# A change to a kernel

A Trainium2 kernel in raw Bass. Each change is traced through the code before it is run; then its result is given, and at the end why.

## The inputs

From the reference program:

~~~python
D_MODEL = 1024
BATCH = 1
SEQ = 512
DEPTH = 2
DEC_BATCH = 1
DEC_SEQ = 256
PAST_LEN = 128
N_MIXERS = 2
N_A = (DEPTH + 1) // 2
N_B = DEPTH // 2
CHUNK = 64
EPS = 1e-6
MLSTM_HEADS = 4
MLSTM_QK = D_MODEL // 2
MLSTM_V = D_MODEL
MLSTM_DK = MLSTM_QK // MLSTM_HEADS
MLSTM_DV = MLSTM_V // MLSTM_HEADS
MLSTM_IN = 2 * MLSTM_QK + 2 * MLSTM_V + 4 * MLSTM_HEADS
M_INIT = -1e30
GLA_HEADS = 4
GLA_K = D_MODEL // 2
GLA_V = D_MODEL
GLA_DK = GLA_K // GLA_HEADS
GLA_DV = GLA_V // GLA_HEADS
GLA_RANK = 16
GLA_TAU = 16.0
GLA_IN = 2 * GLA_K + 2 * GLA_V + 2 * GLA_RANK
D_FF = ((8 * D_MODEL // 3 + 255) // 256) * 256
kernel_name = "bidir_mlstm_gla_hybrid_encoder"
_drawn_inputs = setup_inputs
def setup_inputs(seed: int = 0) -> dict:
    key = jax.random.key(seed)
    ks = jax.random.split(key, 20)
    f32 = jnp.float32
    nrm = lambda k, s, sc: jax.random.normal(k, s, f32) * sc
    gate_offset = jnp.repeat(jnp.array([0.0, 3.0, 0.0, 3.0], f32), MLSTM_HEADS)
    return {
        "x_prompt": nrm(ks[0], (BATCH, SEQ, D_MODEL), 1.0),
        "x_sample": nrm(ks[1], (DEC_BATCH, DEC_SEQ, D_MODEL), 1.0),
        "norm_mix_g": 1.0 + nrm(ks[2], (DEPTH, D_MODEL), 0.02),
        "norm_ffn_g": 1.0 + nrm(ks[3], (DEPTH, D_MODEL), 0.02),
        "norm_final_g": 1.0 + nrm(ks[4], (D_MODEL,), 0.02),
        "mlstm_w_in": nrm(ks[5], (N_A, D_MODEL, MLSTM_IN), D_MODEL ** -0.5),
        "mlstm_b_gate": gate_offset + nrm(ks[6], (N_A, 4 * MLSTM_HEADS), 0.1),
        "mlstm_head_g": 1.0 + nrm(ks[7], (N_A, MLSTM_V), 0.02),
        "mlstm_w_out": nrm(ks[8], (N_A, MLSTM_V, D_MODEL), MLSTM_V ** -0.5),
        "gla_w_in": nrm(ks[9], (N_B, D_MODEL, GLA_IN), D_MODEL ** -0.5),
        "gla_w_a2": nrm(ks[10], (N_B, 2, GLA_RANK, GLA_K), GLA_RANK ** -0.5),
        "gla_b_a": nrm(ks[11], (N_B, 2, GLA_K), 0.1),
        "gla_head_g": 1.0 + nrm(ks[12], (N_B, GLA_V), 0.02),
        "gla_w_out": nrm(ks[13], (N_B, GLA_V, D_MODEL), GLA_V ** -0.5),
        "ffn_w_gu": nrm(ks[14], (DEPTH, D_MODEL, 2 * D_FF), D_MODEL ** -0.5),
        "ffn_w_down": nrm(ks[15], (DEPTH, D_FF, D_MODEL), D_FF ** -0.5),
    }
def setup_inputs(seed=0):
    import zlib
    import numpy as np
    out = dict(_drawn_inputs(seed))
    spreads = {}
    factors = {'norm_ffn_g': 2.774,
     'norm_final_g': 2.872,
     'mlstm_head_g': 3.997,
     'gla_b_a': 2.954,
     'gla_head_g': 6.312}
    for name, (base, spread) in spreads.items():
        noise = np.random.default_rng([zlib.crc32(name.encode()), seed]).standard_normal(out[name].shape)
        drawn = base * np.exp(spread * noise) if base else spread * noise
        out[name] = __import__('jax').numpy.asarray(drawn.astype(out[name].dtype))
    for name, factor in factors.items():
        out[name] = (out[name] * factor).astype(out[name].dtype)
    return out
~~~

## The kernel

This version passes the check below. Parts that the changes do not touch are left out, as marked.

~~~python
from contextlib import ExitStack
import concourse.bass as bass
from concourse import mybir
F32 = mybir.dt.float32
F32R = mybir.dt.float32r
ALU = mybir.AluOpType
ACT = mybir.ActivationFunctionType
P = 128
SEQS = (512, 256)
T = sum(SEQS)
HT = T // 2
TT = T // P
D = 1024
KC = D // P
NH = 4
DK = 128
DV = 256
QK = NH * DK
DFF = 2816
W = 256
EPS = 1e-6
M_INIT = -1e30
GLA_TAU = 16.0
RANK = 16
PIVOT = P // 2 - 1
BLOCKS = (8, 8, 6)
PAIRS = 25
# ... lines 28 to 34 stand in the diff
LAST_T = (3, 3, 3, 3, 5, 5)
OUTS = [(0, 0), (0, 1), (0, 2), (0, 3), (1, 3), (1, 2), (1, 1), (1, 0), (0, 4), (0, 5), (1, 5), (1, 4)]
TURN_AT, SCORES_AT = (4, 6), 7
OUT_BANKS = [6 + i % 2 for i in range(12 * NH)]
GATE_BANK = 4
MAXIMA_AT = (1, 4, 8)
MAXIMA_BANKS = [(7, 6, 5)] + [(5, 5, 5)] * (NH - 1)
# ... lines 42 to 46 left out
KEY_BANK = (7, 3)
# ... lines 48 to 61 left out
def build(nc, x_prompt, x_sample, norm_mix_g, norm_ffn_g, norm_final_g,
# ... lines 63 to 65 left out
    w_in = [w[0].rearrange("(k p) n -> p k n", p=P) for w in (mlstm_w_in, gla_w_in)]
# ... lines 67 to 69 left out
    with ExitStack() as ctx:
        def sb(name, shape, dt=F32, to=ctx):
            return to.enter_context(nc.sbuf_tensor(name, shape, dt))
        def sem(name):
            return ctx.enter_context(nc.semaphore(name))
# ... lines 75 to 80 left out
        xT = sb("xT", [P, KC, T])
# ... lines 82 to 91 left out
        raw, w_hi, w_lo = zip(slot_0, slot_1)
        decay, hs_m = (decay_0, decay_1), (hs_m0, hs_m1)
        x_keep = nc.dram_tensor("x_keep", [P, KC, T], F32).ap()
        ht = sb("ht", [P, 4, HT])
# ... lines 96 to 100 left out
        rstd = sb("rstd", [P, 2, HT])
        sq_sum = sb("sq_sum", [P, 2, HT])
# ... lines 103 to 107 left out
        ones = sb("ones", [P, P])
        ident = sb("ident", [P, P])
        with ExitStack() as r:
            vec_rows = sb("vec_rows", [64, P], F32, r)
            cols = sb("cols", [P, TT, 100], F32, r)
            gate_raw = sb("gate_raw", [P, KC, 2 * RANK], F32, r)
        w_a2 = sb("w_a2", [96, 2, QK], F32R)
        vec = sb("vec", [P, 64])
        gate_bias = sb("gate_bias", [P, 1])
# ... lines 117 to 119 left out
        eps_col = sb("eps_col", [P, 1])
        x_sq = sb("x_sq", [P, TT])
        rms = sb("rms", [P, 2, TT])
# ... lines 123 to 125 left out
        h_hi = sb("h_hi", [P, KC, T], F32R)
        h_lo = sb("h_lo", [P, KC, T], F32R)
        state = sb("state", [P, 2, DV])
        hs_g = [sb("hs_g0", [P, TT, DV]), hs_g1]
# ... lines 130 to 132 left out
        HV = 2 * T + TT * (DV + 1)
        HR = -(-HV // 4) * 4
        with ExitStack() as r:
            xs = sb("xs", [P, TT, D], F32, r)
# ... lines 137 to 142 left out
        with ExitStack() as r:
            g_hi = sb("g_hi", [P, KC, P], F32R, r)
            g_lo = sb("g_lo", [P, KC, P], F32R, r)
            with ExitStack() as r2:
                g_pre = sb("g_pre", [100, T], F32, r2)
                g_soft = sb("g_soft", [100, T], F32, r2)
                g_log = sb("g_log", [64, T], F32, r2)
                g_cum = sb("g_cum", [64, T], F32, r2)
                g_cols = sb("g_cols", [P, T], F32, r2)
            with ExitStack() as r2:
                sg = sb("sg", [P, 4, HT], F32, r2)
                at = sb("at", [P, 4, HT], F32, r2)
                w_a2_raw = sb("w_a2_raw", [96, 2, QK], F32, r2)
        o_gate = sb("o_gate", [P, KC, T])
        bank = [ctx.enter_context(nc.psum_tensor(f"bank{i}", [P, 512], F32)) for i in range(8)]
        q_of = [qkv[:, h, 0:T] for h in range(NH)]
        k_of = [qkv[:, h, T:2 * T] for h in range(NH)]
        v_all = qkv[:, :, 2 * T:HV].rearrange("p h (t n) -> p h t n", t=TT)
        y_hi = [y_parts[:, c // 2, (c % 2) * T:(c % 2 + 1) * T] for c in range(KC)]
        y_lo = [y_parts[:, c // 2, (2 + c % 2) * T:(3 + c % 2) * T] for c in range(KC)]
# ... lines 163 to 169 stand in the diff
        y_stored = sem("y_stored")
        x_kept = sem("x_kept")
        x_back = [sem(f"x_back{i}") for i in range(4)]
        consts = sem("consts")
        vec_t, vec_ready = sem("vec_t"), sem("vec_ready")
# ... lines 175 to 181 stand in the diff
        ht_ready, hi_ready, lo_ready = sem("ht_ready"), sem("hi_ready"), sem("lo_ready")
        gw_zero, gw_hi, gw_lo = sem("gw_zero"), sem("gw_hi"), sem("gw_lo")
        gate_mm, gate_rows = sem("gate_mm"), sem("gate_rows")
        gate_act, gate_dve = sem("gate_act"), sem("gate_dve")
        cols_t, cols_ready = sem("cols_t"), sem("cols_ready")
        v_ones = sem("v_ones")
        a_hi_done, a_ready = sem("a_hi_done"), sem("a_ready")
        st_ready, cm_ready, exp_done, mask_done, p_ready = (
            sem("st_ready"), sem("cm_ready"), sem("exp_done"), sem("mask_done"), sem("p_ready"))
        pv_ready, den_step, fin_done = sem("pv_ready"), sem("den_step"), sem("fin_done")
# ... lines 192 to 197 left out
        a_mm, a_taken, a_masked, a_summed = sem("a_mm"), sem("a_taken"), sem("a_masked"), sem("a_summed")
        a2_zero, a2_split, rows_hi = sem("a2_zero"), sem("a2_split"), sem("rows_hi")
        kt_ready, kt_taken, u_ready, first_state, state_step = (
            sem("kt_ready"), sem("kt_taken"), sem("u_ready"), sem("first_state"), sem("state_step"))
        o_mm = sem("o_mm")
        gate_done = sem("gate_done")
        fin_scaled, last_sq, tok_sum, rms_done, rms_inv, fin_t = (
            sem("fin_scaled"), sem("last_sq"), sem("tok_sum"), sem("rms_done"), sem("rms_inv"), sem("fin_t"))
        fin_copied = [sem(f"fin_copied{i}") for i in range(2)]
        halves = [slice(0, HT), slice(HT, T)]
# ... lines 208 to 233 stand in the diff
                sp.dma_start(gate_bias[at_p:at_p + 4, :],
                             mlstm_b_gate[0, c:c + 4].rearrange("(p a) -> p a", a=1)).then_inc(bias_loaded, 16)
            def keep_x(L):
                sp.wait_ge(ht_ready, NORM_S[2 * L] + 16)
                sp.dma_start(x_keep[:, :, :], xT[:, :, :]).then_inc(x_kept, 16)
            def bring_x(n):
                sp.dma_start(xT[:, 2 * n:2 * n + 2, :], x_keep[:, 2 * n:2 * n + 2, :]).then_inc(x_back[n], 16)
            def load_gate(L, h):
                n = 2 * (PAIRS * L + PO) + h
                sp.wait_ge(w_lo_ready, n if h else n - 1)
# ... lines 244 to 302 left out
        def _(pe):
            def mm(out, lhsT, rhs, start, stop):
                return nc.tensor.matmul(out, lhsT, rhs, start=start, stop=stop)
            def side_by_side(groups, parts, half, kdim, before=None, k_from=0, k_end=True):
                r_hi, r_lo = parts
                lasts = []
                for k in range(k_from, kdim):
                    if before is not None:
                        before(k)
                    r0, r1 = r_hi(k)[:, halves[half]], r_lo(k)[:, halves[half]]
                    end = k == kdim - 1 and k_end
                    for out, wh, wl in groups:
                        mm(out, wh(k), r0, k == 0, False)
                        mm(out, wh(k), r1, False, False)
                        last = mm(out, wl(k), r0, False, end)
                        if end:
                            lasts.append(last)
                return lasts
            h_of = (lambda k: h_hi[:, k, :]), (lambda k: h_lo[:, k, :])
            y_of = (lambda k: y_hi[k]), (lambda k: y_lo[k])
            a_of = (lambda k: a_hi[:, k, :]), (lambda k: a_lo[:, k, :])
            def tile_begin(q, s):
                pe.wait_ge(w_lo_ready, 2 * q + s + 1)
                pe.wait_ge(taken[s], 4 * q)
            def of_tile(s, g):
                cs = slice(g % 2 * P, (g % 2 + 1) * P)
                return bank[4 * s + g][:, 0:HT], lambda k: w_hi[s][:, k, cs], lambda k: w_lo[s][:, k, cs]
            def tile_group(s, g, parts, kdim, before=None):
                last, = side_by_side([of_tile(s, g)], parts, g // 2, kdim, before)
                last.then_inc(mm_done[s], 1)
            def tile_seq(q, s, parts, kdim, before=(None,) * 4, hook=None):
                hook = hook or {}
                tile_begin(q, s)
                for g in range(4):
                    tile_group(s, g, parts, kdim, before[g])
# ... lines 338 to 347 stand in the diff
                    pe.wait_ge(lo_ready, NORM_S[e] + 8 * half + k + 1)
                return before
# ... lines 350 to 374 stand in the diff
                return before
            def first_out(L, g, k0, k1):
                for last in side_by_side([of_tile(0, g)], y_of, g // 2, k1, y_before(L, g // 2), k0, k1 == KC):
                    last.then_inc(mm_done[0], 1)
            def gate_filler(q0):
                at = [0]
                def fill(n):
                    for _ in range(n):
                        unit, step = divmod(at[0], 3 * KC)
                        h, g = divmod(unit, 4)
                        k, part = divmod(step, 3)
                        if step == 0:
# ... lines 387 to 390 left out
                            else:
                                before = unit - 1
                                pe.wait_ge(taken[before // 4 % 2], 4 * (q0 + PO + before // 8) + before % 4 + 1)
                        cs = slice(g % 2 * P, (g % 2 + 1) * P)
# ... lines 395 to 486 left out
            def gla(q0):
# ... lines 488 to 604 left out
                pe.wait_ge(taken[1], 4 * (q0 + POUT))
                pe.wait_ge(a_taken, 3 * NH)
                return lambda g: turn(NH - 1, g, 4 + g)
# ... lines 608 to 643 stand in the diff
                    pe.wait_ge(a2_split, 2)
                    pe.wait_ge(taken[0], 4 * (q0 + PK) + 4)
                    logit(0, 0, 0, 3)
                    pe.wait_ge(taken[1], 4 * (q0 + PK) + 4)
                    logit(0, 0, 1, 7)
                for i in range(2):
                    for s in range(2):
                        tile_begin(i + q0 + PVAL, s)
                        for t in range(TT):
                            out = bank[4 * s + t // 2][:, (t % 2) * W:(t % 2 + 1) * W]
                            ts = slice(t * P, (t + 1) * P)
                            for k in range(KC):
                                mm(out, h_hi[:, k, ts], w_hi[s][:, k, :], k == 0, False)
                                mm(out, h_lo[:, k, ts], w_hi[s][:, k, :], False, False)
                                last = mm(out, h_hi[:, k, ts], w_lo[s][:, k, :], False, k == KC - 1)
# ... lines 659 to 718 left out
                        def before(k):
                            pe.wait_ge(a_ready, f0 + 4 * (k // 2) + 2 * half + k % 2 + 1)
# ... lines 721 to 736 left out
            for half in range(2):
# ... lines 738 to 747 left out
                for t in range(3 * half, 3 * half + 3):
                    for hf in range(2):
# ... lines 750 to 755 left out
                        for c in range(4):
                            last = nc.tensor.transpose(bank[1 + n % 4][:, c * P:(c + 1) * P],
# ... lines 758 to 760 left out
        def _(act):
            def split(q, s, wait=True):
                act.wait_ge(raw_loaded[s], 16 * (q + 1))
                if wait:
                    act.wait_ge(mm_done[s], 4 * q)
                nc.scalar.copy(w_hi[s][:, :, :], raw[s][:, :, :]).then_inc(w_hi_ready, 1)
            def split_gate(L, h):
                n = PAIRS * L + PO
                act.wait_ge(raw_loaded[h % 2], 16 * (n + h // 2 + 1))
                act.wait_ge(mm_done[(h + 1) % 2 if h else 0], 4 * (n + (h + 1) // 2))
                nc.scalar.copy(w_hi[0][:, :, :], raw[0][:, :, :]).then_inc(w_hi_ready, 1)
            def take_gate(L, u):
                h, g = divmod(u, 4)
# ... lines 774 to 780 stand in the diff
            def high(s, out):
                act.wait_ge(ht_ready, s + 1)
                nc.scalar.copy(out, ht[:, s % 4, :]).then_inc(hi_ready, 1)
            def log_exp_table():
                nc.scalar.preload_act_table_set("natural_log_exp_and_others")
            def norm_rstd(e, half):
                act.wait_ge(ss_done, 2 * e + half + 1)
                nc.scalar.activation(rstd[:, half, :], bank[3 * half][:, 0:HT], ACT.Ln,
                                     bias=eps_col[:, 0:1], scale=1.0 / D).then_inc(ln_done, 1)
                act.wait_ge(ln_done, 2 * e + half + 1)
                nc.scalar.activation(rstd[:, half, :], rstd[:, half, :], ACT.Exp, scale=-0.5).then_inc(rstd_done, 1)
            def norm_high(e, half, chunks=range(KC)):
# ... lines 793 to 798 stand in the diff
                norm_rstd(e, 1)
                norm_high(e, 1)
            def y_high(L, h, g):
                high(Y_S[L] + 4 * h + g, y_hi[2 * h + g % 2][:, halves[g // 2]])
            def take(q, s, g, b=None):
                act.wait_ge(mm_done[s], 4 * q + (g + 1))
                return bank[4 * s + g if b is None else b][:, 0:HT]
            def head_norm(h, hs, order, taken):
                for n, t in enumerate(order):
# ... lines 808 to 810 left out
                    nc.scalar.activation(junk[:, :], hs[:, t, :], ACT.Square,
                                         accum_out=head_sq[:, h % 2, t:t + 1]).then_inc(hsq_done, 1)
                act.wait_ge(hsq_done, TT * (h + 1))
                nc.scalar.activation(head_rstd[:, h % 2, :], head_sq[:, h % 2, :], ACT.Ln,
                                     bias=eps_col[:, 0:1], scale=1.0 / DV).then_inc(hln_done, 1)
                act.wait_ge(hln_done, h + 1)
                nc.scalar.activation(head_rstd[:, h % 2, :], head_rstd[:, h % 2, :], ACT.Exp,
                                     scale=-0.5).then_inc(hrstd_done, 1)
# ... lines 819 to 821 left out
            def mlstm():
# ... lines 823 to 842 left out
                for h in range(NH):
# ... lines 844 to 855 left out
                    else:
                        act.wait_ge(mm_done[1], 4 * POUT)
# ... lines 858 to 869 stand in the diff
                    order = (3, 2, 1, 0, 5, 4)
                    head_norm(h, hs_m[h % 2], order,
# ... lines 872 to 875 left out
            def softplus(h, d, out):
                n = 2 * h + d
                act.wait_ge(z_abs, n + 1)
                nc.scalar.activation(out, out, ACT.Exp).then_inc(z_exp, 1)
# ... lines 880 to 897 left out
            def gla():
# ... lines 899 to 936 left out
                for h in range(NH):
# ... lines 938 to 969 left out
                    else:
# ... lines 971 to 977 left out
                        act.wait_ge(mm_done[1], 4 * (PAIRS + POUT))
                        split(PAIRS + POUT, 0)
                        gate_function(1, h)
                        output_norm(h, 1)
                        output_norm(h, 2)
# ... lines 983 to 1015 stand in the diff
                            h = 2 * s + g % 2
                            src = take(q, s, g)
                            dst = (k_of if kind else q_of)[h][:, halves[g // 2]]
                            ins = nc.scalar.mul(dst, src, 1.0 if kind else float(DK) ** -0.5)
                            ins.then_inc(taken[s], 1)
                            if s == 1 and g == 0:
# ... lines 1022 to 1043 stand in the diff
                split(q0 + PVAL, 1)
                take_values(0, 0)
                split(q0 + PVAL + 1, 0)
                take_values(0, 1)
                split(q0 + PVAL + 1, 1)
                if L == 1:
                    exponentials(0, 0)
                    softplus(0, 1, ht[:, 2:4, :])
# ... lines 1052 to 1108 left out
        def _(dve):
            V = nc.vector
            def split(q, s):
                dve.wait_ge(w_hi_ready, 2 * q + s + 1)
                V.tensor_tensor(w_lo[s][:, :, :], raw[s][:, :, :], w_hi[s][:, :, :].bitcast(F32),
                                ALU.subtract).then_inc(w_lo_ready, 1)
# ... lines 1115 to 1121 left out
            def norm_half(e, half, chunks=range(KC)):
                dve.wait_ge(rstd_done, 2 * e + half + 1)
                for c in chunks:
                    s = NORM_S[e] + 8 * half + c
                    ring(s)
                    V.scalar_tensor_tensor(out=ht[:, s % 4, :], in0=xT[:, c, halves[half]], scalar=gain[e][:, c:c + 1],
                                           in1=rstd[:, half, :], op0=ALU.mult, op1=ALU.mult).then_inc(ht_ready, 1)
# ... lines 1129 to 1267 left out
            def gla():
# ... lines 1269 to 1343 left out
                split(PAIRS + POUT, 1)
            V.memset(ones[:, :], 1.0).then_inc(consts, 1)
            V.memset(eps_col[:, :], EPS).then_inc(consts, 1)
            dve.wait_ge(consts, 4)
            V.tensor_tensor(sel[:, :], ident[0:100, 0:36], ident[0:100, 64:100], ALU.add)
# ... lines 1349 to 1389 stand in the diff
                    dve.wait_ge(rows_hi, half + 3)
                    V.tensor_tensor(dst[64:96, :], src[64:96, :], dst[64:96, :].bitcast(F32), ALU.subtract
                                    ).then_inc(gate_rows, 1)
            for L in range(2):
# ... lines 1394 to 1405 stand in the diff
                    dve.wait_ge(gate_act, 3)
                    step(V.scalar_tensor_tensor(out=g_log[0:36, :], in0=g_pre[64:100, :], scalar=0.0,
                                                in1=g_soft[64:100, :], op0=ALU.min, op1=ALU.subtract))
                    dve.wait_ge(gate_dve, 1)
                    for p in (slice(0, 36), slice(32, 36)):
                        for n_s, (a, b) in enumerate(((0, SEQS[0]), (SEQS[0], T))):
                            ts = slice(a, b) if p.start == 0 else slice(b - 1, a - 1 if a else None, -1)
                            step(V.tensor_tensor_scan(g_cum[p, ts], ones[p, 0:1].to_broadcast([p.stop - p.start, b - a]),
                                                      g_log[p, ts], 0.0, ALU.mult, ALU.add))
                        dve.wait_ge(gate_dve, 3 if p.start == 0 else 5)
# ... lines 1416 to 1418 left out
                    for p in (slice(0, 36), slice(32, 36)):
                        for a, b in ((0, SEQS[0]), (SEQS[0], T)):
                            ts = slice(a, b) if p.start == 0 else slice(b - 1, a - 1 if a else None, -1)
                            step(V.tensor_tensor_scan(g_soft[p, ts], ones[p, 0:1].to_broadcast([p.stop - p.start, b - a]),
                                                      g_cols[p, ts], M_INIT, ALU.mult, ALU.max))
                        dve.wait_ge(gate_dve, 8 if p.start == 0 else 10)
                    step(V.tensor_tensor(g_log[0:36, :], g_cum[0:36, :], g_soft[0:36, :], ALU.add))
                    V.memset(rows_m[32:64, :].bitcast(mybir.dt.uint32), 0).then_inc(rows_hi, 1)
                    dve.wait_ge(rows_hi, 1)
                    V.tensor_copy(rows_m[0:36, :], g_soft[0:36, :]).then_inc(rows_hi, 1)
# ... lines 1429 to 1434 stand in the diff
                    log_gates(0, d, flat[:, 0:T], flat[:, T:2 * T], b0_sum[:, d, :])
                    pivots(0, d, b0_sum[:, d, :])
                if L == 1:
                    logits(0, 0, (3, 7), [ht[:, 0, :], ht[:, 1, :]])
# ... lines 1439 to 1542 left out
        def _(pool):
# ... lines 1544 to 1557 left out
            def norm_low(e, half):
                for c in range(KC):
                    low(NORM_S[e] + 8 * half + c, h_lo[:, c, halves[half]], h_hi[:, c, halves[half]])
# ... lines 1561 to 1575 left out
            def causal(ap, d, tiles, done):
                sign = 1 if d == 0 else -1
                pat = [[sign, P]] if tiles == 1 else [[0, tiles], [sign, P]]
                G.affine_select(out=ap, in_=ap, pattern=pat, compare_op=ALU.is_ge, fill=0.0, base=0,
                                channel_multiplier=-sign).then_inc(done, 1)
            def mlstm():
                def masks(h, piece):
                    for k, (d, j) in enumerate(PIECES[piece]):
# ... lines 1584 to 1589 stand in the diff
                    if h + 1 < NH:
                        masks(h + 1, 0)
                        masks(h + 1, 1)
# ... lines 1593 to 1598 stand in the diff
                        y_low(0, h - 1, 2)
                        y_low(0, h - 1, 3)
                for g in range(4):
                    y_low(0, NH - 1, g)
            def gla():
                def scale_qk(h, d):
                    for i, (part, of) in enumerate(((qe, q_of), (ke, k_of))[:2 if h else 1]):
                        pool.wait_ge(e_ready, 6 * h + 3 * d + i + 2)
                        p = part[:, h % 2, d, :]
                        G.tensor_tensor(p, p, of[h], ALU.mult).then_inc(qk_ready, 1)
# ... lines 1609 to 1626 left out
            G.memset(ident[:, :], 0.0).then_inc(sq_mul, 1)
            pool.wait_ge(sq_mul, 1)
            G.affine_select(out=ident[:, :], in_=ident[:, :], compare_op=ALU.not_equal, fill=1.0, base=0,
                            pattern=[[-1, P]], channel_multiplier=1).then_inc(consts, 1)
            G.memset(gate_bias[:, :], 0.0).then_inc(consts, 1)
            G.memset(den[:, :], 0.0).then_inc(a_ready, 4)
# ... lines 1633 to 1640 stand in the diff
                squares(q0 + POUT, 2 * L + 1)
                for b, nb in enumerate(BLOCKS):
                    with pool.Fori(0, nb // 2) as i:
                        q = i + q0 + PGU[b]
                        f = i + (FFP * L + sum(BLOCKS[:b]) // 2)
                        for g in range(4):
                            c = bass.ds(i * 2 + g % 2, 1)
                            hs = halves[g // 2]
                            src = at[:, g:g + 1, :]
# ... lines 1650 to 1678 left out
~~~

## The check

Each version is built for the chip and then run in the instruction-level simulator with its race detector on. The run must end, and the outputs must be finite and agree with the reference within bounds. A version can fail by a data race, a semaphore race, a deadlock, NaN or inf, wrong values, a read of memory that it has not written, or a refusal by the build. The simulator fills memory that was never written with NaN and refuses most reads of bytes that still belong to an earlier tile.

## Change 1, to the kernel above

~~~diff
--- before.py
+++ after.py
@@ -28,7 +28,7 @@
 PQ, PK, PVAL, PO, POUT = 0, 1, 2, 4, 6
 PGU, PDN = (8, 14, 20), (12, 18, 23)
 FFP = sum(BLOCKS) // 2
-X_BANK = [(1, 2, 3, 4, 5, 6, 7, 1), (5, 6, 7, 2, 3, 5, 6, 7)]
+RING = (2, 3, 5, 6)
 NORM_S = (0, 32, 48, 80)
 Y_S = (16, 64)
 FIRST_T = (0, 0, 0, 0, 4, 4)
@@ -163,7 +163,8 @@
         gain = [vec[:, 8 * e:8 * e + 8] for e in range(5)]
         head_g = [vec[:, 40:48], vec[:, 48:56]]
         b_a = vec[:, 56:64]
-        x_loaded = [sem(f"x_loaded{t}") for t in range(TT)]
+        x_loaded = [sem(f"x_loaded{i}") for i in range(4)]
+        first_raw, first_hi, first_lo = sem("first_raw"), sem("first_hi"), sem("first_lo")
         vec_loaded, bias_loaded, a2_loaded = sem("vec_loaded"), sem("bias_loaded"), sem("a2_loaded")
         gate_w_loaded = sem("gate_w_loaded")
         raw_loaded = [sem(f"raw_loaded{s}") for s in range(2)]
@@ -175,7 +176,7 @@
         w_hi_ready, w_lo_ready = sem("w_hi_ready"), sem("w_lo_ready")
         mm_done = [sem(f"mm_done{s}") for s in range(2)]
         taken = [sem(f"taken{s}") for s in range(2)]
-        x_t, x_taken = sem("x_t"), sem("x_taken")
+        x_t, rcol_done, gate_scaled, o_scaled = sem("x_t"), sem("rcol_done"), sem("gate_scaled"), sem("o_scaled")
         x_sq_done, x_diag = sem("x_sq_done"), sem("x_diag")
         sq_mul, sq_acc = sem("sq_mul"), sem("sq_acc")
         ss_done, ln_done, rstd_done = sem("ss_done"), sem("ln_done"), sem("rstd_done")
@@ -208,26 +209,21 @@
         block = ctx.enter_context(nc.Block())
         @block.sync
         def _(sp):
-            def load_x(t):
-                src = x_prompt[0, t * P:(t + 1) * P, :] if t < 4 else x_sample[0, (t - 4) * P:(t - 3) * P, :]
-                sp.dma_start(xs[:, t, :], src).then_inc(x_loaded[t], 16)
-            load_x(0)
-            load_x(1)
-            load_x(2)
-            srcs = [norm_mix_g[0], norm_ffn_g[0], norm_mix_g[1], norm_ffn_g[1], norm_final_g,
-                    mlstm_head_g[0], gla_head_g[0]]
-            for i, src in enumerate(srcs):
-                sp.dma_start(vec_rows[8 * i:8 * i + 8, :], src.rearrange("(c p) -> c p", p=P)).then_inc(vec_loaded, 16)
-            sp.dma_start(vec_rows[56:64, :], gla_b_a[0].rearrange("d (h p) -> (d h) p", p=P)).then_inc(vec_loaded, 16)
+            def load_x(half, part):
+                cs = slice(512 * part, 512 * (part + 1))
+                for t in range(3 * half, 3 * half + 3):
+                    src = x_prompt[0, t * P:(t + 1) * P, cs] if t < 4 else x_sample[0, (t - 4) * P:(t - 3) * P, cs]
+                    sp.dma_start(xs[:, t, cs], src).then_inc(x_loaded[2 * half + part], 16)
             def load_w(q, s, src, wait=True):
                 if wait:
                     sp.wait_ge(w_lo_ready, 2 * q + s - 1)
                 sp.dma_start(raw[s][:, 0:src.shape[1], :], src).then_inc(raw_loaded[s], 16)
-            sp.dma_start(gate_raw[:, :, 0:16], w_in[0][:, :, 3072:3088]).then_inc(gate_w_loaded, 16)
-            load_w(0, 0, w_in[0][:, :, 0:W], wait=False)
-            load_x(3)
-            load_x(4)
-            load_x(5)
+            load_x(0, 0)
+            sp.dma_start(raw[0][:, 0:4, :], w_in[0][:, 0:4, 0:W]).then_inc(first_raw, 16)
+            load_x(0, 1)
+            sp.dma_start(raw[0][:, 4:8, :], w_in[0][:, 4:8, 0:W]).then_inc(raw_loaded[0], 16)
+            load_x(1, 0)
+            load_x(1, 1)
             load_w(0, 1, w_in[0][:, :, W:2 * W], wait=False)
             sp.wait_ge(consts, 4)
             for at_p, c in ((0, 0), (32, 8), (64, 4), (96, 12)):
@@ -338,10 +334,7 @@
                     if g in hook:
                         hook[g]()
             def sum_squares(e, half):
-                if e == 0:
-                    pe.wait_ge(x_diag, 3 * (half + 1))
-                else:
-                    pe.wait_ge(sq_acc, 16 * e - 2 + 2 * half)
+                pe.wait_ge(sq_acc, 16 * e - 2 + 2 * half)
                 mm(bank[3 * half][:, 0:HT], ones[:, :], sq_sum[:, half, :], True, True).then_inc(ss_done, 1)
             def parts_of(e, half):
                 def before(k):
@@ -350,25 +343,62 @@
             pe.wait_ge(consts, 4)
             pe.wait_ge(vec_loaded, 16 * 8)
             nc.tensor.transpose(bank[7][:, 0:64], vec_rows[:, :], ident[0:64, 0:64]).then_inc(vec_t, 1)
-            def x_chunks(half):
+            def x_chunk(i):
+                half, c = divmod(i, 8)
+                pe.wait_ge(x_loaded[2 * half + c // 4], 48)
+                if i >= 4:
+                    pe.wait_ge(ht_ready, i - 3)
+                    pe.wait_ge(hi_ready, i - 3)
                 for t in range(3):
-                    pe.wait_ge(x_loaded[3 * half + t], 16)
-                for c in range(KC):
-                    j = 8 * half + c
-                    if j == 6:
+                    last = nc.tensor.transpose(bank[RING[i % 4]][:, t * P:(t + 1) * P],
+                                               xs[:, 3 * half + t, c * P:(c + 1) * P], ident[:, :])
+                last.then_inc(x_t, 1)
+            def spread_rstd(half):
+                pe.wait_ge(x_diag, 3 * (half + 1))
+                if half:
+                    pe.wait_ge(rstd_done, 1)
+                mm(bank[7][:, 0:HT], ones[:, :], sq_sum[:, half, :], True, True).then_inc(ss_done, 1)
+            def opening():
+                def gates(half):
+                    return bank[4 + half][:, 0:HT], lambda k: g_hi[:, k, :], lambda k: g_lo[:, k, :]
+                def before_0(k):
+                    if k:
+                        for i in {1: (4,), 2: (5,), 3: (6,), 4: (7,), 5: (8, 9), 6: (10, 11), 7: (12, 13)}[k]:
+                            x_chunk(i)
+                    if k == 7:
                         pe.wait_ge(vec_ready, 1)
-                    if j == 7:
-                        pe.wait_ge(x_taken, 1)
-                    if half:
-                        pe.wait_ge(x_taken, max(8, j - 4))
-                    for t in range(3):
-                        last = nc.tensor.transpose(bank[X_BANK[half][c]][:, t * P:(t + 1) * P],
-                                                   xs[:, 3 * half + t, c * P:(c + 1) * P], ident[:, :])
-                    last.then_inc(x_t, 1)
-                    if j == 3:
-                        sum_squares(0, 0)
-            x_chunks(0)
-            x_chunks(1)
+                        spread_rstd(0)
+                    if k == 4:
+                        pe.wait_ge(w_lo_ready, 1)
+                    pe.wait_ge(lo_ready, k + 1)
+                def before_1(k):
+                    if k == 3:
+                        spread_rstd(1)
+                    pe.wait_ge(lo_ready, 8 + k + 1)
+                for i in range(4):
+                    x_chunk(i)
+                pe.wait_ge(gw_lo, 2)
+                pe.wait_ge(first_lo, 1)
+                lasts = side_by_side([of_tile(0, 0), of_tile(0, 1), gates(0)], h_of, 0, KC, before_0)
+                lasts[2].then_inc(gate_mm, 1)
+                for last in lasts[:2]:
+                    last.then_inc(mm_done[0], 1)
+                pe.wait_ge(gate_scaled, 1)
+                x_chunk(14)
+                x_chunk(15)
+                tile_begin(0, 1)
+                tile_group(1, 0, h_of, KC)
+                pe.wait_ge(ht_ready, 16)
+                pe.wait_ge(hi_ready, 16)
+                lasts = side_by_side([of_tile(0, 2), of_tile(0, 3), gates(1)], h_of, 1, KC, before_1)
+                lasts[2].then_inc(gate_mm, 1)
+                for last in lasts[:2]:
+                    last.then_inc(mm_done[0], 1)
+                pe.wait_ge(gate_scaled, 2)
+                tile_group(1, 1, h_of, KC)
+                tile_group(1, 2, h_of, KC)
+                pe.wait_ge(rstd_done, 2)
+                tile_group(1, 3, h_of, KC)
             def y_before(L, half):
                 def before(k):
                     pe.wait_ge(lo_ready, Y_S[L] + 4 * (k // 2) + 2 * half + k % 2 + 1)
@@ -608,36 +638,26 @@
             for L in range(2):
                 q0 = PAIRS * L
                 e = 2 * L
-                pe.wait_ge(gw_lo, L + 2)
-                def gates_and(half, gs=()):
+                def gates_and(half, gs):
                     gates = (bank[4 + half][:, 0:HT], lambda k: g_hi[:, k, :], lambda k: g_lo[:, k, :])
-                    of_half = parts_of(e, half)
-                    def before(k):
-                        if L == 0 and half == 0 and k == 2:
-                            pe.wait_ge(x_taken, 13)
-                            sum_squares(0, 1)
-                        of_half(k)
-                    lasts = side_by_side([gates] + [of_tile(0, g) for g in gs], h_of, half, KC, before)
+                    lasts = side_by_side([gates] + [of_tile(0, g) for g in gs], h_of, half, KC, parts_of(e, half))
                     lasts[0].then_inc(gate_mm, 1)
                     for last in lasts[1:]:
                         last.then_inc(mm_done[0], 1)
-                tile_begin(q0, 0)
                 if L == 0:
-                    pe.wait_ge(x_taken, 8)
-                    pe.wait_ge(ln_done, 1)
-                gates_and(0, (0, 1))
-                if L == 1:
+                    opening()
+                else:
+                    pe.wait_ge(gw_lo, 3)
+                    tile_begin(q0, 0)
+                    gates_and(0, (0, 1))
                     sum_squares(e, 1)
-                tile_begin(q0, 1)
-                pe.wait_ge(gate_rows, 2 * L + 1)
-                tile_group(1, 0, h_of, KC)
-                if L == 0:
-                    pe.wait_ge(x_taken, 16)
-                    pe.wait_ge(ln_done, 2)
-                gates_and(1, (2, 3))
-                pe.wait_ge(gate_rows, 2 * L + 2)
-                for g in range(1, 4):
-                    tile_group(1, g, h_of, KC)
+                    tile_begin(q0, 1)
+                    pe.wait_ge(gate_rows, 3)
+                    tile_group(1, 0, h_of, KC)
+                    gates_and(1, (2, 3))
+                    pe.wait_ge(gate_rows, 4)
+                    for g in range(1, 4):
+                        tile_group(1, g, h_of, KC)
                 for s in range(2):
                     tile_seq(q0 + PK, s, h_of, KC)
                 if L == 1:
@@ -774,7 +794,10 @@
                 src = take(PAIRS * L + PO + h // 2, h % 2, g, GATE_BANK)
                 nc.scalar.copy(o_gate[:, 2 * h + g % 2, halves[g // 2]], src).then_inc(taken[h % 2], 1)
             def gate_function(L, h):
-                act.wait_ge(taken[h % 2], 4 * (PAIRS * L + PO + h // 2 + 1))
+                if L:
+                    act.wait_ge(taken[h % 2], 4 * (PAIRS + PO + h // 2 + 1))
+                else:
+                    act.wait_ge(o_scaled, 2 * (h + 1))
                 o = o_gate[:, 2 * h:2 * h + 2, :]
                 nc.scalar.activation(o, o, ACT.Silu if L else ACT.Sigmoid).then_inc(gate_done, 1)
                 log_exp_table()
@@ -793,6 +816,7 @@
                 for c in chunks:
                     high(NORM_S[e] + 8 * half + c, h_hi[:, c, halves[half]])
             def norm(e, q):
+                log_exp_table()
                 norm_rstd(e, 0)
                 norm_high(e, 0)
                 split(q, 1)
@@ -858,12 +882,12 @@
                         split(POUT, 0)
                         y_high(0, h - 1, 0)
                         y_high(0, h - 1, 1)
-                    gate_function(0, h)
                     if more:
                         decays(h + 1, 2)
                     if h:
                         y_high(0, h - 1, 2)
                         y_high(0, h - 1, 3)
+                    gate_function(0, h)
                     if more:
                         take_gate(0, 4 * h + 4)
                         take_gate(0, 4 * h + 5)
@@ -983,33 +1007,77 @@
                 split(PAIRS + POUT, 1)
                 for g in range(4):
                     y_high(1, NH - 1, g)
-            def input_squares(half):
-                for t in range(3 * half, 3 * half + 3):
-                    act.wait_ge(x_loaded[t], 16)
-                    if t:
-                        act.wait_ge(x_sq_done, t)
-                    nc.scalar.activation(w_hi[1][:, 0:D // W, :], xs[:, t, :].rearrange("p (k n) -> p k n", n=W),
-                                         ACT.Square, accum_out=x_sq[:, t:t + 1]).then_inc(x_sq_done, 1)
+            for i, src in enumerate([norm_mix_g[0], None, norm_ffn_g[0], norm_mix_g[1], norm_ffn_g[1], norm_final_g,
+                                     mlstm_head_g[0], gla_head_g[0], gla_b_a[0]]):
+                if i == 1:
+                    act.dma_start(gate_raw[:, :, 0:16], w_in[0][:, :, 3072:3088]).then_inc(gate_w_loaded, 16)
+                    continue
+                e = i - (i > 1)
+                src = src.rearrange("(c p) -> c p", p=P) if i < 8 else src.rearrange("d (h p) -> (d h) p", p=P)
+                act.dma_start(vec_rows[8 * e:8 * e + 8, :], src).then_inc(vec_loaded, 16)
+            def x_high(i):
+                half, c = divmod(i, 8)
+                act.wait_ge(x_t, i + 1)
+                nc.scalar.mul(h_hi[:, c, halves[half]], bank[RING[i % 4]][:, 0:HT], gain[0][:, c:c + 1]
+                              ).then_inc(hi_ready, 1)
+            def input_square(t):
+                junk_x = o_gate[:, :, :].rearrange("p k n -> p (k n)")[:, t * D:(t + 1) * D]
+                act.wait_ge(x_loaded[2 * (t // 3)], 48)
+                act.wait_ge(x_loaded[2 * (t // 3) + 1], 48)
+                nc.scalar.activation(junk_x, xs[:, t, :], ACT.Square, accum_out=x_sq[:, t:t + 1]).then_inc(x_sq_done, 1)
+            def token_rstd(half):
+                ts = slice(3 * half, 3 * half + 3)
+                act.wait_ge(x_sq_done, 3 * (half + 1))
+                nc.scalar.activation(rms[:, 0, ts], x_sq[:, ts], ACT.Ln, bias=eps_col[:, 0:1], scale=1.0 / D
+                                     ).then_inc(ln_done, 1)
+                act.wait_ge(ln_done, half + 1)
+                nc.scalar.activation(rms[:, 0, ts], rms[:, 0, ts], ACT.Exp, scale=-0.5).then_inc(rcol_done, 1)
+            log_exp_table()
             act.wait_ge(consts, 4)
-            input_squares(0)
+            act.wait_ge(vec_ready, 1)
+            x_high(0)
+            x_high(1)
+            act.wait_ge(first_raw, 16)
+            nc.scalar.copy(w_hi[0][:, 0:4, :], raw[0][:, 0:4, :]).then_inc(first_hi, 1)
             act.wait_ge(gate_w_loaded, 16)
             act.wait_ge(gw_zero, 1)
             for a in range(2):
                 src = gate_raw[:, :, 8 * a:8 * a + 8].rearrange("p k (b r) -> p k b r", b=2)
                 dst = g_hi[:, :, :].rearrange("p k (b a r) -> p k b a r", b=2, a=2)[:, :, :, a, 0:4]
                 nc.scalar.copy(dst, src).then_inc(gw_hi, 1)
-            norm_rstd(0, 0)
-            split(0, 0, wait=False)
-            norm_high(0, 0, range(4))
-            input_squares(1)
-            norm_high(0, 0, range(4, 8))
-            act.wait_ge(x_sq_done, TT)
+            x_high(2)
+            x_high(3)
+            x_high(4)
+            act.wait_ge(raw_loaded[0], 16)
+            nc.scalar.copy(w_hi[0][:, 4:8, :], raw[0][:, 4:8, :]).then_inc(w_hi_ready, 1)
+            for i in range(3):
+                x_high(5 + i)
+                input_square(i)
+            token_rstd(0)
+            x_high(8)
+            x_high(9)
             split(0, 1, wait=False)
-            norm_rstd(0, 1)
-            norm_high(0, 1)
+            for i in range(3):
+                x_high(10 + 2 * i)
+                x_high(11 + 2 * i)
+                input_square(3 + i)
+            token_rstd(1)
             for L in range(2):
                 q0 = PAIRS * L
-                for kind in range(2):
+                if L == 0:
+                    split(1, 0)
+                    act.wait_ge(gate_rows, 2)
+                    nc.scalar.activation(g_soft[64:100, :], g_pre[64:100, :], ACT.Abs).then_inc(gate_act, 1)
+                    act.wait_ge(gate_act, 1)
+                    nc.scalar.activation(g_soft[64:100, :], g_soft[64:100, :], ACT.Exp, scale=-1.0).then_inc(gate_act, 1)
+                    act.wait_ge(gate_act, 2)
+                    nc.scalar.activation(g_soft[64:100, :], g_soft[64:100, :], ACT.Ln,
+                                         bias=ones[64:100, 0:1]).then_inc(gate_act, 1)
+                    split(1, 1)
+                    split(2, 0)
+                    act.wait_ge(gate_dve, 11)
+                    nc.scalar.activation(g_cols[64:100, :], g_log[0:36, :], ACT.Exp, scale=-1.0).then_inc(gate_act, 1)
+                for kind in range(2 * L):
                     q = q0 + kind
                     for s in range(2):
                         for g in range(4):
@@ -1022,22 +1090,19 @@
                                 split(q + 1, 0)
                     if kind == 0:
                         split(q + 1, 1)
-                if L == 0:
-                    act.wait_ge(gate_rows, 2)
-                    nc.scalar.activation(g_soft[64:100, :], g_pre[64:100, :], ACT.Abs).then_inc(gate_act, 1)
-                    act.wait_ge(gate_act, 1)
-                    nc.scalar.activation(g_soft[64:100, :], g_soft[64:100, :], ACT.Exp, scale=-1.0).then_inc(gate_act, 1)
-                    act.wait_ge(gate_act, 2)
-                    nc.scalar.activation(g_soft[64:100, :], g_soft[64:100, :], ACT.Ln,
-                                         bias=ones[64:100, 0:1]).then_inc(gate_act, 1)
-                    act.wait_ge(gate_dve, 11)
-                    nc.scalar.activation(g_cols[64:100, :], g_log[0:36, :], ACT.Exp, scale=-1.0).then_inc(gate_act, 1)
                 if L == 1:
                     log_exp_table()
                     softplus(0, 0, ht[:, 2:4, :])
                 def take_values(i, s):
                     for g in range(3):
                         act.wait_ge(mm_done[s], 4 * (q0 + PVAL + i) + (g + 1 + (g == 2)))
+                        if L == 0:
+                            for t in range(2 * g, 2 * g + 2):
+                                last = nc.scalar.mul(v_all[:, 2 * i + s, t, 0:DV],
+                                                     bank[4 * s + g][:, (t % 2) * DV:(t % 2 + 1) * DV],
+                                                     rms[:, 0, t:t + 1])
+                            last.then_inc(taken[s], 2 if g == 2 else 1)
+                            continue
                         nc.scalar.copy(v_all[:, 2 * i + s, 2 * g:2 * g + 2, 0:DV],
                                        bank[4 * s + g][:, :].rearrange("p (t n) -> p t n", t=2)
                                        ).then_inc(taken[s], 2 if g == 2 else 1)
@@ -1349,41 +1414,67 @@
             dve.wait_ge(vec_t, 1)
             V.tensor_copy(vec[:, :], bank[7][:, 0:64]).then_inc(vec_ready, 1)
             dve.wait_ge(vec_ready, 1)
-            def input_sums(half):
+            def x_chunk(i):
+                half, c = divmod(i, 8)
+                dve.wait_ge(x_t, i + 1)
+                V.tensor_copy(xT[:, c, halves[half]], bank[RING[i % 4]][:, 0:HT]).then_inc(ht_ready, 1)
+            def x_low(i):
+                dve.wait_ge(ht_ready, i + 1)
+                dve.wait_ge(hi_ready, i + 1)
+                V.scalar_tensor_tensor(out=h_lo[:, i, halves[0]], in0=xT[:, i, halves[0]], scalar=gain[0][:, i:i + 1],
+                                       in1=h_hi[:, i, halves[0]].bitcast(F32), op0=ALU.mult, op1=ALU.subtract
+                                       ).then_inc(lo_ready, 1)
+            def diagonal(half):
+                dve.wait_ge(rcol_done, half + 1)
                 for t in range(3):
-                    dve.wait_ge(x_sq_done, 3 * half + t + 1)
                     V.tensor_scalar(sq_sum[:, half, t * P:(t + 1) * P], ident[:, :],
-                                    x_sq[:, 3 * half + t:3 * half + t + 1], None, ALU.mult).then_inc(x_diag, 1)
-            def input_chunks(half, chunks=range(KC)):
-                for c in chunks:
-                    dve.wait_ge(x_t, 8 * half + c + 1)
-                    V.tensor_copy(xT[:, c, halves[half]], bank[X_BANK[half][c]][:, 0:HT]).then_inc(x_taken, 1)
-            input_sums(0)
-            input_chunks(0)
+                                    rms[:, 0, 3 * half + t:3 * half + t + 1], None, ALU.mult).then_inc(x_diag, 1)
+            def take_rstd(half):
+                dve.wait_ge(ss_done, half + 1)
+                V.tensor_copy(rstd[:, half, :], bank[7][:, 0:HT]).then_inc(rstd_done, 1)
+                dve.wait_ge(rstd_done, half + 1)
+            def take_scaled(kind, s, g):
+                dve.wait_ge(mm_done[s], 4 * kind + (g + 1))
+                dst = (k_of if kind else q_of)[2 * s + g % 2][:, halves[g // 2]]
+                V.scalar_tensor_tensor(out=dst, in0=bank[4 * s + g][:, 0:HT], scalar=1.0 if kind else float(DK) ** -0.5,
+                                       in1=rstd[:, g // 2, :], op0=ALU.mult, op1=ALU.mult).then_inc(taken[s], 1)
+            for i in range(2):
+                x_chunk(i)
+                x_low(i)
+            dve.wait_ge(first_hi, 1)
+            V.tensor_tensor(w_lo[0][:, 0:4, :], raw[0][:, 0:4, :], w_hi[0][:, 0:4, :].bitcast(F32), ALU.subtract
+                            ).then_inc(first_lo, 1)
             for a in range(2):
                 dve.wait_ge(gw_hi, a + 1)
                 src = gate_raw[:, :, 8 * a:8 * a + 8].rearrange("p k (b r) -> p k b r", b=2)
                 hi = g_hi[:, :, :].rearrange("p k (b a r) -> p k b a r", b=2, a=2)[:, :, :, a, 0:4]
                 lo = g_lo[:, :, :].rearrange("p k (b a r) -> p k b a r", b=2, a=2)[:, :, :, a, 0:4]
                 V.tensor_tensor(lo, src, hi.bitcast(F32), ALU.subtract).then_inc(gw_lo, 1)
-            dve.wait_ge(x_taken, 8)
-            norm_half(0, 0, range(4))
-            input_chunks(1, range(3))
-            split(0, 0)
-            norm_half(0, 0, range(4, 6))
-            input_chunks(1, range(3, 5))
-            input_sums(1)
-            norm_half(0, 0, range(6, 8))
-            input_chunks(1, range(5, 8))
-            dve.wait_ge(x_taken, 16)
+            for i in range(2, 5):
+                x_chunk(i)
+                x_low(i)
+            dve.wait_ge(w_hi_ready, 1)
+            V.tensor_tensor(w_lo[0][:, 4:8, :], raw[0][:, 4:8, :], w_hi[0][:, 4:8, :].bitcast(F32), ALU.subtract
+                            ).then_inc(w_lo_ready, 1)
+            for i in range(5, 8):
+                x_chunk(i)
+                x_low(i)
+            diagonal(0)
+            for i in range(8, 12):
+                x_chunk(i)
             split(0, 1)
-            norm_half(0, 1, range(4))
+            x_chunk(12)
+            x_chunk(13)
+            take_rstd(0)
             def gates_taken(L, half):
                 dve.wait_ge(gate_mm, 2 * L + half + 1)
                 if L == 0:
+                    pre = g_pre[0:100, halves[half]]
+                    V.tensor_tensor(pre, bank[4 + half][0:100, 0:HT], rstd[0:100, half, :], ALU.mult
+                                    ).then_inc(gate_scaled, 1)
                     dve.wait_ge(bias_loaded, 64)
-                    V.tensor_scalar(g_pre[0:100, halves[half]], bank[4 + half][0:100, 0:HT],
-                                    gate_bias[0:100, 0:1], None, ALU.add).then_inc(gate_rows, 1)
+                    dve.wait_ge(gate_scaled, half + 1)
+                    V.tensor_scalar(pre, pre, gate_bias[0:100, 0:1], None, ALU.add).then_inc(gate_rows, 1)
                 else:
                     src, dst = bank[4 + half][:, 0:HT], rows_g[:, halves[half]]
                     V.tensor_copy(dst, src[0:96, :]).then_inc(rows_hi, 1)
@@ -1394,12 +1485,21 @@
                 q0 = PAIRS * L
                 if L == 0:
                     gates_taken(0, 0)
-                    norm_half(0, 1, range(4, 8))
-                gates_taken(L, 1)
-                split(q0 + 1, 0)
-                split(q0 + 1, 1)
-                split(q0 + 2, 0)
-                if L == 0:
+                    x_chunk(14)
+                    x_chunk(15)
+                    diagonal(1)
+                    take_rstd(1)
+                    dve.wait_ge(x_sq_done, TT)
+                    take_scaled(0, 0, 0)
+                    take_scaled(0, 0, 1)
+                    take_scaled(0, 1, 0)
+                    gates_taken(0, 1)
+                    take_scaled(0, 0, 2)
+                    take_scaled(0, 0, 3)
+                    split(1, 0)
+                    for g in range(1, 4):
+                        take_scaled(0, 1, g)
+                    split(1, 1)
                     def step(ins):
                         ins.then_inc(gate_dve, 1)
                     one = ones[0:36, 0:1]
@@ -1429,6 +1529,16 @@
                     dve.wait_ge(rows_hi, 2)
                     V.tensor_tensor(rows_m[64:100, :], g_soft[0:36, :], rows_m[0:36, :].bitcast(F32), ALU.subtract)
                     V.memset(v_all[:, :, :, DV:DV + 1], 1.0).then_inc(v_ones, 1)
+                    for g in range(4):
+                        take_scaled(1, 0, g)
+                    split(2, 0)
+                    for g in range(4):
+                        take_scaled(1, 1, g)
+                else:
+                    gates_taken(1, 1)
+                    split(q0 + 1, 0)
+                    split(q0 + 1, 1)
+                    split(q0 + 2, 0)
                 def first_gates(d):
                     flat = ht[:, :, :].rearrange("p a n -> p (a n)")
                     minus_abs(0, d, flat[:, 0:T], flat[:, T:2 * T])
@@ -1584,6 +1694,11 @@
                         pool.wait_ge(exp_done, 12 * h + 4 * piece + k + 1)
                         c = OFF[d, j] + (0 if d == 0 else span(d, j)[1] - P)
                         causal(decay[h % 2][:, d, c:c + P], d, 1, mask_done)
+                def scale_gate(h):
+                    pool.wait_ge(taken[h % 2], 4 * (PO + h // 2 + 1))
+                    for c in range(2 * h, 2 * h + 2):
+                        G.tensor_tensor(o_gate[:, c, :], o_gate[:, c, :], rstd[:, :, :].rearrange("p a n -> p (a n)"),
+                                        ALU.mult).then_inc(o_scaled, 1)
                 for piece in range(3):
                     masks(0, piece)
                 for h in range(NH):
@@ -1593,6 +1708,7 @@
                     if h:
                         y_low(0, h - 1, 0)
                         y_low(0, h - 1, 1)
+                    scale_gate(h)
                     if h + 1 < NH:
                         masks(h + 1, 2)
                     if h:
@@ -1633,8 +1749,16 @@
             G.memset(g_cols[:, :], 0.0)
             G.memset(g_hi[:, :, :].bitcast(mybir.dt.uint32), 0)
             G.memset(g_lo[:, :, :].bitcast(mybir.dt.uint32), 0).then_inc(gw_zero, 1)
-            for half in range(2):
-                norm_low(0, half)
+            pool.wait_ge(lo_ready, 8)
+            for c in range(KC):
+                pool.wait_ge(ht_ready, 8 + c + 1)
+                pool.wait_ge(hi_ready, 8 + c + 1)
+                G.tensor_scalar(ht[:, c % 4, :], xT[:, c, halves[1]], gain[0][:, c:c + 1], None, ALU.mult
+                                ).then_inc(sq_mul, 1)
+                sq_steps[0] += 1
+                pool.wait_ge(sq_mul, sq_steps[0])
+                G.tensor_tensor(h_lo[:, c, halves[1]], ht[:, c % 4, :], h_hi[:, c, halves[1]].bitcast(F32),
+                                ALU.subtract).then_inc(lo_ready, 1)
             for L in range(2):
                 q0 = PAIRS * L
                 (gla if L else mlstm)()
~~~

### Trace

1. The hunks, in order.
- Constants: `X_BANK` gives way to `RING = (2, 3, 5, 6)`.
- Semaphores: four `x_loaded`; new `first_raw/hi/lo`, `rcol_done`, `gate_scaled`, `o_scaled`; `x_taken` removed.
- Sync: x loads in 512-column parts; `raw[0]` loads in two halves; vector and gate loads leave.
- TensorE: `sum_squares` loses its e == 0 case; new `x_chunk` (ring banks), `spread_rstd` (bank 7), `opening` (banks 0 to 7); L == 0 calls `opening()`.
- ScalarE: `gate_function` waits on `o_scaled` and moves later; `norm` preloads a table; vector and gate DMAs; `x_high` reads ring banks into `h_hi`; `input_square` writes `o_gate`, `x_sq`; `token_rstd` writes `rms`; values are scaled by `rms`.
- VectorE: `x_chunk` reads ring banks into `xT`; `x_low`, `diagonal`, `take_rstd`, `take_scaled`; gates are scaled by `rstd`.
- GpSimd: `scale_gate`; half-1 `h_lo` through `ht`.

2. The loads. `load_x(half, part)` issues three DMAs of +16 on `x_loaded[2*half+part]`, and every wait asks for 48, the full count. TensorE chunk 0 waits on index 0, chunk 4 on 1, chunk 8 on 2, chunk 15 on 3, matching columns `c*P`. ScalarE loads eight vector rows (e = 0 to 7), so `vec_loaded` reaches 128, the value in `pe.wait_ge(vec_loaded, 16 * 8)`. `first_raw` and `raw_loaded[0]` each get one DMA of 16. The counts agree.

3. Ring writes against readers. Chunk i goes to bank `RING[i % 4]`: 0→2, 1→3, 2→5, 3→6, 4→2, 14→5, 15→6. Can chunk 4 overwrite bank 2 before chunk 0 is read? `pe.wait_ge(ht_ready, i - 3)` and `pe.wait_ge(hi_ready, i - 3)` ask for 1, the two readers of chunk 0. For i = 15 they ask for 12, the readers of chunk 11 in bank 6. The writer side is closed.

4. The two readers of a ring bank. ScalarE:
`act.wait_ge(x_t, i + 1)` then `nc.scalar.mul(h_hi[...], bank[RING[i % 4]][:, 0:HT], ...)`.
VectorE:
`dve.wait_ge(x_t, i + 1)` then `V.tensor_copy(xT[...], bank[RING[i % 4]][:, 0:HT])`.
Both read the same bank over all 128 partitions. Does anything order them?
- Trip 0, bank 2: ScalarE has waited on `consts`, `vec_ready` and `x_t >= 1`. VectorE has waited on `vec_t`, `vec_ready` and `x_t >= 1`. `vec_ready` precedes both reads. The waits on `ht_ready` and `hi_ready` in `x_low(0)` come after the copy of chunk 0. Neither read precedes the other.
- Trip 1, bank 3: VectorE has seen `hi_ready >= 1`, which covers only `x_high(0)`. ScalarE has seen no `ht_ready` at all. The pair is again unordered.
- Trip 5, bank 3: VectorE has seen `hi_ready >= 5` (chunks 0 to 4) and `w_hi_ready >= 1`, which ScalarE raises before `x_high(5)`. ScalarE waits only on `x_t >= 6`.
- Trip 15, bank 6: `x_t >= 16` is raised after TensorE saw readers up to chunk 11, which says nothing of either read of chunk 15.

The Trainium skill, "PSUM — Partial Sum Buffer", states that two engines accessing one bank and quadrant at once raise a collision error, a ScalarE read against a VectorE read included, and that colliding readers mostly get wrong data. Before the change only VectorE read these banks, and ScalarE took `h_hi` from `ht` in SBUF. The finding: an unordered cross-engine pair on bank 2 at chunk 0, released by the same `x_t` increment, and repeated for all sixteen chunks.

5. Deadlock in the opening. `before_0(k)` issues chunks 4 to 13.
- At k = 4 TensorE waits on `w_lo_ready >= 1`. VectorE raises it after chunk 4 and `w_hi_ready >= 1`, which ScalarE raises after `x_high(4)`; chunk 4 was issued at k = 1.
- At k = 6 chunk 11 needs 8 on both counters, which is chunk 7, issued at k = 4.
- At k = 7 chunk 13 needs 10. VectorE runs `diagonal(0)` first, needing `rcol_done >= 1`, which ScalarE gives after `x_high(7)`. Chunks 8 and 9 were issued at k = 5.
- `pe.wait_ge(gate_scaled, 1)` needs `split(0, 1)`, `x_chunk(13)` and `take_rstd(0)`. ScalarE's `split(0, 1)` follows `x_high(9)`, and `ss_done` 1 came at k = 7.
- `spread_rstd(1)` needs `x_diag >= 6`; `diagonal(1)` follows chunk 15 and `token_rstd(1)`, none of which depends on `gate_mm` 2.

Each wait has an earlier producer, so these lines hold no cycle.

6. Banks in the opening's matmul groups. The first pass writes banks 0, 1 and 4, outside the ring. `tile_group(1, 0)` rewrites bank 4 after `gate_scaled >= 1`, the read of the gates. The second pass writes banks 2, 3 and 5 after `ht_ready` and `hi_ready` reach 16. `tile_group(1, 1)` reuses bank 5 after `gate_scaled >= 2`. Bank 7 is written by `spread_rstd(0)` after `vec_ready`, by `spread_rstd(1)` after `rstd_done >= 1`, and by `tile_group(1, 3)` after `rstd_done >= 2`. Every reuse has its wait.

7. Semaphore totals. `ht_ready`, `hi_ready` and `lo_ready` each reach 16, which equals `Y_S[0]`. `lo_ready` has two producers; `pool.wait_ge(lo_ready, 8)` puts GpSimd's increments after VectorE's eight. `ss_done`, `ln_done` and `rstd_done` each reach 2, as `norm_rstd(1, 0)` expects with its wait for 3. `taken[0]` and `taken[1]` each get 8 from `take_scaled` over two kinds. `o_scaled` gains 2 per head, matching `2 * (h + 1)`.

8. New SBUF accesses.
- `junk_x` spans t*1024 up to 6144 = KC*T elements of `o_gate`, in bounds, with a disjoint slice per t.
- `rms[:, 0, ts]` is written by `token_rstd` before `diagonal` reads it under `rcol_done`.
- GpSimd touches only SBUF. At c = 4 it rewrites `ht[:, 0, :]`, last read by the subtract of c = 0; the multiply of c = 1 is issued behind that subtract, and the `sq_mul` wait on that multiply covers both.
- `dve.wait_ge(x_sq_done, TT)` orders the `xs` reads by ScalarE before the writes to `q_of`; the aliasing of `xs` is in lines left out.
- `scale_gate` reads `rstd` after `taken`; the value of `sq_steps` and the body of `ring` are left out.

9. Arithmetic. `h_hi + h_lo` now holds x times gain without the token factor. The factor is applied to q and k by `take_scaled`, to the gates before the bias, to values by `rms[:, 0, t:t + 1]` with tokens on partitions, and to `o_gate` before the sigmoid. A ones matmul against diag(rms) spreads the factor over partitions. The algebra is unchanged.

10. Weighing. The waits form no cycle, the counts match, and the algebra holds. The ScalarE and VectorE reads of one ring bank have no ordering on any schedule, and the first pair occurs at chunk 0, before any other suspect access. The GpSimd reuse of `ht` is covered by its `sq_mul` waits. The forecast is a PSUM bank conflict reported as a data race on bank 2, with some chance left that two reads are tolerated.

Verdict before the run: it fails with a data race (chance of passing: 14 in 100).

### Result

The version failed with a data race.

~~~text
PsumBankConflict: PSUM bank conflict (core 0): Activation READ(bank2) and the earlier DVE READ(bank2) both use PSUM bank 2, partitions 0-31, and nothing orders them: the earlier instruction is DVE instruction #5 and engine Activation is only synchronized with DVE instructions through #4.
Prior Instruction I-9864 : DVE TensorCopy wait:S[x_t]>=1 out=[dt.float32@xT_set:[[6144, 128], [1, 384]]] in=[dt.float32@bank2_set:[[512, 128], [1, 384]]]  update:S[ht_ready]++1
Current Instruction I-8392 : ACT Activation wait:S[x_t]>=1 out=[dt.float32r@h_hi_set:[[6144, 128], [1, 384]]] in=[dt.float32@bank2_set:[[512, 128], [1, 384]], 0, dt.float32@vec_set:[[64, 128], [1, 1]], 0] func=ActivationFunctionType.Identity  update:S[hi_ready]++1
~~~

## Trying a fix

Step 4 found this: Activation in `x_high` and DVE in `x_chunk` both read bank 2 for chunk 0, released by `x_t` alone. `x_high` must wait for `ht_ready` of its chunk, covering all sixteen. Also moved: `junk_x`, since `o_gate` likely reuses the addresses of `g_hi` and `g_lo`.

~~~diff
--- before.py
+++ after.py
@@ -1019,11 +1019,15 @@
                 half, c = divmod(i, 8)
                 act.wait_ge(x_t, i + 1)
+                act.wait_ge(ht_ready, i + 1)
                 nc.scalar.mul(h_hi[:, c, halves[half]], bank[RING[i % 4]][:, 0:HT], gain[0][:, c:c + 1]
                               ).then_inc(hi_ready, 1)
             def input_square(t):
-                junk_x = o_gate[:, :, :].rearrange("p k n -> p (k n)")[:, t * D:(t + 1) * D]
+                junk_x = hs_g[0][:, 0:D // DV, :]
+                if t:
+                    act.wait_ge(x_sq_done, t)
                 act.wait_ge(x_loaded[2 * (t // 3)], 48)
                 act.wait_ge(x_loaded[2 * (t // 3) + 1], 48)
-                nc.scalar.activation(junk_x, xs[:, t, :], ACT.Square, accum_out=x_sq[:, t:t + 1]).then_inc(x_sq_done, 1)
+                nc.scalar.activation(junk_x, xs[:, t, :].rearrange("p (k n) -> p k n", n=DV), ACT.Square,
+                                     accum_out=x_sq[:, t:t + 1]).then_inc(x_sq_done, 1)
             def token_rstd(half):
                 ts = slice(3 * half, 3 * half + 3)
~~~

Each copy into `xT` now precedes the ScalarE read of its bank. No copy waits for that same chunk's `hi_ready`, so no cycle forms. `o_gate` opens after the stack of `g_hi` and `g_lo` closes, so `junk_x` would likely have overwritten both; `hs_g0` holds 1536 elements against 1024 needed and appears idle in the opening. The remaining risk is `rstd`, now live through the mLSTM heads, and faults in left-out lines that the conflict hid. Chance of passing: 66 in 100.

The patched version passed the check.

The run confirms that the version passes with `x_high` held behind the copy of its chunk; it was not run on a chip. That wait cures the fault: the two reads of a bank can no longer overlap. Making VectorE's `x_chunk` wait for `hi_ready` at `i + 1` in its place would order them too, but was not run; both waits together would form a cycle. The move of `junk_x` is inferred from the allocation scopes; no run tested it alone, so it is not proven needed. That `hs_g0` is idle in the opening rests on lines left out.

## Why change 1 failed

The deciding rule is in the message and in the Trainium skill, "PSUM — Partial Sum Buffer": two engines must not access one bank and quadrant at once, reads included. Before the change VectorE was the only reader of the transposed chunks.

A chip can be harmed too (not run): that page reports status 1004 and mostly wrong data for colliding readers when accesses overlap, and here both reads can start on the same increment.

The trace in hindsight. Step 4 decided it, with the right bank, chunk and pair. One clause of step 4 is too wide: before the change VectorE alone read the transposed chunks, but ScalarE read these banks at other points, in `norm_rstd` and `take`. Step 8 checked `junk_x` for bounds and disjoint slices, but not against `g_hi` and `g_lo`, whose scope closes just before `o_gate` is allocated; no run shows whether that overlap would have been refused.

Step 2's eight vector rows are eight loads of eight rows each; its total of 128 stands. The result settles the doubt of step 10: two unordered reads of one bank and quadrant by two engines are refused. GpSimd's rewrite of `ht[:, c % 4, :]` in step 8 was left as it was, and the patched version passed, so the check does not refuse it. Each Q7 core finishes its share of the subtract of c = 0 before it starts the multiply of c = 1, and GpSimd waits on that multiply's `sq_mul` before it comes to c = 4, so the rewrite is safe.

To carry over. When a change adds a second engine as reader of one PSUM bank and quadrant, check that the two reads are ordered against each other; a shared wait on the matmul or transpose that filled the bank does not do that.
